# A change to a kernel

A Trainium2 kernel in raw Bass. Each change is traced through the code before it is run; then its result is given, and at the end why.

## The inputs

From the reference program:

~~~python
D_MODEL = 1024
BATCH = 1
SEQ = 256
DEPTH = 2
N_MIXERS = 2
ROPE_THETA = 500000.0
ROT_DIM = 16
Q_BLOCK = 128
NORM_EPS = 1e-6
NEG_INF = -1e30
DA_HEAD_DIM = 64
DA_V_DIM = 2 * DA_HEAD_DIM
DA_HEADS = D_MODEL // DA_V_DIM
NSA_HEAD_DIM = 64
NSA_HEADS = D_MODEL // NSA_HEAD_DIM
NSA_KV_GROUPS = 2
NSA_HEADS_PER_GROUP = NSA_HEADS // NSA_KV_GROUPS
NSA_CMP_BLOCK = 32
NSA_CMP_STRIDE = 16
NSA_CMP_HIDDEN = 4 * NSA_HEAD_DIM
NSA_SEL_BLOCK = 64
NSA_TOP_N = 16
NSA_WINDOW = 512
NSA_FORCE = 1e4
NSA_IN_DIM = NSA_HEADS * NSA_HEAD_DIM + 6 * NSA_KV_GROUPS * NSA_HEAD_DIM + 3 * NSA_HEADS
MOE_GROUPS = 4
MOE_EXPERTS_PER_GROUP = 8
MOE_EXPERTS = MOE_GROUPS * MOE_EXPERTS_PER_GROUP
MOE_TOP_K = 2
MOE_HIDDEN = D_MODEL // 4
HEAD_DIM = 64
D_MIX = D_MODEL
GROUP_W = D_MIX // 4
N_HEADS_A = GROUP_W // HEAD_DIM
N_HEADS_B = GROUP_W // HEAD_DIM
N_GROUPS_C = 4
N_GROUPS_D = 4
MOBA_BLOCK = 256
MOBA_TOPK = 3
QBLOCK = 128
ROPE_DIM = HEAD_DIM // 4
SGU_CHUNK = 128
D_FF = 2816
def setup_inputs(seed=0):
    out = dict(first_inputs(seed))
    for name, value in second_inputs(seed + 1).items():
        if name != "x":
            out[name + "_2"] = value
    return out
def setup_inputs(seed=0):
    import zlib
    import numpy as np
    out = dict(_drawn_inputs(seed))
    spreads = {}
    factors = {'diff_lambda': 7.032,
     'diff_subln_g': 4.088,
     'nsa_cmp_pos': 27.484,
     'nsa_cmp_b1': 31.457,
     'moe_b_group': 22.791,
     'moe_b_expert': 22.981,
     'b_forget_2': 64.0,
     'sgu_ln_g_2': 8.0,
     'sgu_ln_b_2': 31.315,
     'sgu_b_2': 3.593,
     'conv_b_2': 6.704,
     'pool_scale_2': 3.676}
    for name, (base, spread) in spreads.items():
        noise = np.random.default_rng([zlib.crc32(name.encode()), seed]).standard_normal(out[name].shape)
        drawn = base * np.exp(spread * noise) if base else spread * noise
        out[name] = __import__('jax').numpy.asarray(drawn.astype(out[name].dtype))
    for name, factor in factors.items():
        out[name] = (out[name] * factor).astype(out[name].dtype)
    return out
~~~

## The kernel

This version passes the check below. Parts that the changes do not touch are left out, as marked.

~~~python
from contextlib import ExitStack
import numpy as np
import concourse.bass as bass
from concourse import mybir
SEQ, D, P = 256, 1024, 128
NT, NC = SEQ // P, D // P
ROT = 8
EXPERTS, GROUPS, PER_GROUP, HID = 32, 4, 8, 256
FF = 2816
FF_GROUPS = FF // HID
NSA_IN, IN2 = 1840, 2308
CMP_N = 15
ROT_EPS, LN_EPS = 1e-6, 1e-5
ALPHA = 4.0 ** 0.25
LAMBDA_INIT = 0.2
NEG = -1e30
SLOTS, UNIT = 3, 2048
HALF = UNIT // 2
C_ID, C_TRI, C_ONE, C_MASK, C_EVEN = 0, 128, 256, 384, 512
C_CB, C_C01, C_R4, C_R32, C_INV = 640, 670, 700, 704, 736
C_COS, C_SIN, C_REP, C_BLK, C_PICK, C_BAND, C_END = 744, 760, 776, 904, 912, 928, 2976
R_ADAB, R_NG, R_C, R_SUB, R_B1, R_PS, R_SB, R_END = 0, 48, 80, 88, 89, 93, 97, 105
N_ADA = 0
FIRST = 8
N_IN = {"a0": FIRST, "a1": FIRST + 16 + 96}
N_OUT = {"a0": FIRST + 12, "a1": N_IN["a1"] + 12}
N_CMP = N_IN["a1"] + 6
N_EXP = {"m0": FIRST + 16, "m1": N_OUT["a1"] + 4}
# ... lines 29 to 35 left out
COUNT = {"m0": EXPERTS, "m1": EXPERTS, "f0": FF_GROUPS, "f1": FF_GROUPS}
# ... lines 37 to 45 left out
def unit_up(tag, e, part, later=False):
    return N_EXP[tag] + (3 * e + part - 1 if e >= 1 or later else part)
def unit_down(tag, e):
    return N_EXP[tag] + 4 + 3 * e - (2 if e == COUNT[tag] - 1 else 0)
def halves(n):
    return 2 * (n - FIRST) + 2
def recurring():
    att = {"a0": 16, "a1": 32, "s0": 8, "s1": 8}
    units = {"a0": 8, "a1": 32, "s0": 8, "s1": 8}
    subs = ("a0", "m0", "a1", "m1", "s0", "f0", "s1", "f1")
    lns = ("first", "ln1_0", "ln2_0", "ln1_1", "ln2_1")
# ... lines 57 to 71 left out
    for kind in ("taps", "taps_gate", "conv", "conv_value"):
        r[kind] = {"f0": FF_GROUPS, "f1": FF_GROUPS}
    for kind in ("tap1", "tap2"):
# ... lines 75 to 87 stand in the diff
    parts = name.split("_")
    for n in range(1, len(parts)):
        tag, kind = "_".join(parts[:n]), "_".join(parts[n:])
        if kind in RECUR and tag in RECUR[kind]:
            return tag, kind
    return None, name
# ... lines 94 to 130 left out
def build(nc, A, out):
    f32, i32 = mybir.dt.float32, mybir.dt.int32
    ACT, ALU = mybir.ActivationFunctionType, mybir.AluOpType
    X = mybir.AxisListType.X
    ds = bass.ds
    with ExitStack() as ctx:
        sems = {}
        def S(name):
            name = split(name)[1]
            if name not in sems:
                sems[name] = ctx.enter_context(nc.semaphore(name))
            return sems[name]
        def nth(name, n):
            tag, kind = split(name)
            if kind == "a1_hidden_done":
                return S("halves_used"), halves(N_CMP + 2 * n - 1)
            if kind.endswith("_in_done"):
                return S("halves_used"), halves(unit_in(kind[:2], n - 1))
            if kind.endswith("_out_done"):
                return S("halves_used"), halves(N_OUT[kind[:2]] + n - 1)
            if tag is None:
                return S(name), n
            order = list(RECUR[kind])
            return S(name), n + sum(RECUR[kind][t] for t in order[:order.index(tag)])
        def sb(name, shape, dt=f32):
            return ctx.enter_context(nc.sbuf_tensor(name, shape, dt))
        ring = sb("ring", [P, SLOTS, UNIT])
        cst = sb("cst", [P, C_BAND])
        x = sb("x", [P, NT, D])
        xn = sb("xn", [P, NT, D])
# ... lines 161 to 170 left out
        gbc = sb("gbc", [P, 2, D])
# ... lines 172 to 177 left out
        ahi, alo = sb("ahi", [P, 2, 512], fr), sb("alo", [P, 2, 512], fr)
# ... lines 179 to 183 left out
        rows = sb("rows", [P, 3, P])
# ... lines 185 to 192 left out
        sm = sb("sm", [P, 64])
# ... lines 194 to 201 left out
        sub_squares = [rows[:, 0:2, :].rearrange("p a n -> p (a n)"), lamt[:, :, :].rearrange("p a n -> p (a n)")]
        sub_squares += [rs[:, 4 * i:4 * i + 4, :].rearrange("p a n -> p (a n)") for i in range(2)]
# ... lines 204 to 210 stand in the diff
        bfor = sb("bfor", [P, 4])
        pw = sb("pw", [P, 2, 64])
# ... lines 213 to 233 left out
        cvc = acc[:, 5120:5296].rearrange("p (w n) -> p w n", w=4)
# ... lines 235 to 240 stand in the diff
            return bank[b][:, :].rearrange("p (c n) -> p c n", c=2)
        def slot(n):
            return ring[:, n % SLOTS, :]
        def half(n, h):
            b = (2 * n + h) % 4
            return whi[:, b, :], wlo[:, b, :]
        def landed(eng, n, more=0):
            eng.wait_ge(*nth(f"weights_landed{n % SLOTS}", 16 * (n // SLOTS + 1) + 32 * more))
        def used(eng, n, more=0):
            eng.wait_ge(S("halves_used"), halves(n) + 12 * more)
# ... lines 251 to 256 left out
            def sync(self):
                self.eng.wait_ge(self.sem, self.n)
# ... lines 259 to 356 left out
        def _(pool_eng):
            g = pool_eng
            def aux(name, dst, src):
                g.dma_start(dst, src).then_inc(S(name), 16)
# ... lines 361 to 364 left out
            g.memset(rows[:, :, :], 0.0).then_inc(S("rows_clear"), 1)
# ... lines 366 to 373 left out
            aux("rows_landed", ra[R_PS:R_PS + 4, :], A["pool_scale_2"].rearrange("l (c p) -> (l c) p", p=P))
            aux("rows_landed", ra[R_SB:R_SB + 8, :], A["sgu_b_2"].rearrange("l g t -> (l g) t"))
# ... lines 376 to 381 stand in the diff
            aux("lam_landed", lamt[:, :, :].rearrange("p a b -> p (a b)"),
# ... lines 383 to 402 left out
            for q in range(32):
# ... lines 404 to 410 left out
                k, part = divmod(q, 4)
                at = UNIT + part * HALF
# ... lines 413 to 419 left out
            with g.Fori(0, 15) as i:
                for q in range(4):
# ... lines 422 to 428 stand in the diff
            aux("cmpw_landed", cw2[:, :, 64:128], A["nsa_cmp_w2"][0, 0].rearrange("(c p) n -> p c n", p=P))
            aux("cmpw_landed", cw2[:, :, 128:192], A["nsa_cmp_w2"][0, 1].rearrange("(c p) n -> p c n", p=P))
# ... lines 431 to 435 left out
            for l in range(2):
                if l == 0:
                    g.wait_ge(*nth("first_done", 1))
# ... lines 439 to 450 left out
                g.wait_ge(*nth(f"ln1_{l}_done", 1))
# ... lines 452 to 457 left out
        def _(pe):
            def mm(o, l, r, start=True, stop=True):
                return pe.matmul(o, l, r, start=start, stop=stop, skip_group_check=True)
            def columns(first, n, tag):
                for i in range(first, first + n):
                    last = pe.transpose(bank[7][:, i * P:i * P + P], rows[:, i, :], ident)
                last.then_inc(S(tag), 1)
            def mod_columns(vectors, b):
                for v in vectors:
                    for c in range(NC):
                        at = v * D + c * P
                        last = mm(bank[b][:, v * 8 + c:v * 8 + c + 1], acc[:, at:at + P], ones[:, 0:1])
                last.then_inc(S("modc_ready"), 1)
            def mod_gates(b):
                for n, v in enumerate((2, 5)):
# ... lines 473 to 479 stand in the diff
                            if c == 0:
# ... lines 481 to 491 stand in the diff
                if out_of is None:
# ... lines 493 to 495 left out
                else:
# ... lines 497 to 502 stand in the diff
                        for k in range(ks):
                            first = h == 0 and t == 0 and k == 0
# ... lines 505 to 507 left out
                            mm(o, xh, Wh[:, k, :], start=first)
                            mm(o, xh, Wl[:, k, :], start=False)
# ... lines 510 to 516 stand in the diff
                for i, (view, c) in enumerate(sources):
# ... lines 518 to 525 left out
            def attend(tag, after=None):
# ... lines 527 to 552 left out
                def values(u):
# ... lines 554 to 562 left out
                    if tag == "a1" and U["w"] == 1:
                        g_ = U["h"] // 8
                        if u == 1:
                            pe.wait_ge(*nth("cmp_ready", 2))
# ... lines 567 to 575 left out
            def experts(tag):
                count = COUNT[tag]
                def up(e, i=0):
                    for part in range(2):
# ... lines 580 to 585 stand in the diff
                                for k in range(4):
# ... lines 587 to 591 left out
                            last.then_inc(S("halves_used"), 1)
                def down(e, i=0, start=False):
                    n = unit_down(tag, e)
                    pe.wait_ge(*nth(f"{tag}_aT", i * 2 + e + 1))
                    for c in range(2):
                        split_ready(n, c, i)
                        Wh, Wl = half(n, c)
                        for t in range(NT):
                            a = slice(c * SEQ + t * P, c * SEQ + t * P + P)
                            for j in range(2):
                                o, w = bank[2 * t + j][:, :], slice(j * 512, (j + 1) * 512)
                                mm(o, ahi[:, e % 2, a], Wh[:, w], start=start and c == 0)
                                mm(o, ahi[:, e % 2, a], Wl[:, w], start=False)
                                last = mm(o, alo[:, e % 2, a], Wh[:, w], start=False)
                        last.then_inc(S("halves_used"), 1)
# ... lines 607 to 612 stand in the diff
                                      start=k == 0, stop=k == NC - 1)
# ... lines 614 to 633 left out
                if count % 2:
                    down(count - 3)
                    up(count - 1)
                down(count - 2)
# ... lines 638 to 654 stand in the diff
            head_transposes("a0", [(z, P * i) for i in range(16)])
# ... lines 656 to 667 left out
            for u in range(8):
                last = mm(pair(u // 2)[:, u % 2, :], ident[0:8, u:u + 1].broadcast_to([8, P]), cbT[0:8, :])
# ... lines 670 to 681 stand in the diff
            pe.wait_ge(*nth("a1_z", 4))
            for v in range(2):
                for g_ in range(2):
                    for tp in range(2):
                        for t in range(NT):
                            c = 1024 + v * 128 + g_ * 64
                            at = (v * 2 + g_) * 128 + t * 64
# ... lines 689 to 692 left out
            for v in range(2):
                pe.wait_ge(*nth("blk_ready", v + 1))
                o = bank[1 + 2 * v][0:30, 0:HID]
                for m in range(4):
                    n, h = N_CMP + 2 * v + m // 2, m % 2
                    split_ready(n, h)
                    Wh, Wl = (w.rearrange("p (k n) -> p k n", k=4) for w in half(n, h))
# ... lines 700 to 704 left out
                    last.then_inc(S("halves_used"), 1)
# ... lines 706 to 732 left out
            for t in range(NT):
                for h in range(16):
                    r = slice(64 * (h % 2), 64 * (h % 2) + 64)
                    at = (t * 8 + h // 2) * 16
# ... lines 737 to 740 left out
            for g_ in range(2):
                for t in range(NT):
                    last = pe.transpose(bank[5][:, g_ * 256 + t * P:g_ * 256 + t * P + P],
                                        pc[:, t, 8 * g_:8 * g_ + 8, :].rearrange("p h n -> p (h n)"), ident)
            last.then_inc(S("pc_turned"), 1)
# ... lines 746 to 758 stand in the diff
                for g_ in range(4):
                    last = pe.transpose(bank[3][:, g_ * P:(g_ + 1) * P], sgw[:, g_, :], ident)
# ... lines 761 to 767 left out
                mm(bank[1][0:4, P:SEQ], fox[:, 3, 4:8], tri, start=False).then_inc(S("cum_done"), 1)
                pe.wait_ge(*nth(f"{tag}_z", 10))
                for g_ in range(4):
                    o = bank[0][64 * (g_ % 2):64 * (g_ % 2) + 64, (g_ // 2) * SEQ:(g_ // 2 + 1) * SEQ]
                    for t in range(NT):
                        at = (t * 4 + g_) * SEQ
# ... lines 774 to 783 left out
                for t in range(NT):
                    for g_ in range(4):
                        at = t * SEQ + g_ * 64
# ... lines 787 to 796 left out
                head_transposes(tag, [(z, c) for c in (0, 128, 256, 384, 768, 896, 1024, 1152)])
# ... lines 798 to 814 stand in the diff
                act.activation(sm[:, at + n:at + 2 * n], sm[:, at:at + n], ACT.Sqrt).then_inc(S(f"{tag}_rstd"), 1)
            def hT_copy(tag, scale=None, bias=None):
                for c in (0, 1, 4, 5):
                    act.wait_ge(*nth(f"{tag}_xT", c // 2 + 1))
                    kw = {} if scale is None else dict(scale=scale[:, c:c + 1], bias=bias[:, c:c + 1])
                    f = ACT.Copy if scale is None else ACT.Identity
                    act.activation(hT[:, c, :], pair(4 + c // 2)[:, c % 2, :], f, **kw)\
                       .then_inc(S(f"{tag}_hT_act"), 1)
            def split(n, more=0):
                landed(act, n, more)
                for h in range(2):
                    if n >= FIRST + 2:
                        act.wait_ge(S("halves_used"), halves(n - 2) - 1 + h + 12 * more)
                    act.activation(half(n, h)[0], slot(n)[:, h * HALF:(h + 1) * HALF], ACT.Copy)\
                       .then_inc(S("high_parts"), 1)
            def z_copy(tag, j):
# ... lines 831 to 833 left out
                act.activation(z[:, :, c:c + w], pair(4 + j % 4)[:, :, 0:w], ACT.Copy).then_inc(S(f"{tag}_z"), 1)
# ... lines 835 to 842 left out
            def out_splits(tag):
                for j in range(4):
                    split(N_OUT[tag] + j + 2)
# ... lines 846 to 853 left out
            def attend(tag):
                jobs, units, ends = attention(tag)
                unit_of = {j: n for n, u in enumerate(units) for j in u["jobs"]}
                for j in range(len(jobs) + (5 if tag == "a0" else 3)):
# ... lines 858 to 873 left out
                    if tag == "a0" and j - 4 in ends:
                        u = ends[j - 4]
                        act.wait_ge(*nth("a0_o", u + 1))
                        act.activation(sub_squares[u], oT[:, u, :], ACT.Square).then_inc(S("sub_sq"), 1)
            def experts(tag):
                count = COUNT[tag]
                def silu(e, i=0, wait=True):
                    used(act, unit_up(tag, e, 1), i)
                    if wait:
                        act.wait_ge(*nth(f"{tag}_aT", i * 2 + e - 1))
                    src = bank[4 + 2 * (e % 2)][:, :]
                    if tag[0] == "f":
# ... lines 886 to 891 left out
                        src = cvt[:, e % 2, 0:2, :].rearrange("p c n -> p (c n)")
                    act.activation(sil[:, e % 2, :], src, ACT.Silu).then_inc(S(f"{tag}_silu"), 1)
# ... lines 894 to 897 left out
                first = N_EXP[tag]
# ... lines 899 to 916 left out
            act.activation(sm[:, 12:14], sm[:, 10:12], ACT.Exp).then_inc(S("lam_exp"), 1)
            act.wait_ge(*nth("angles", 1))
# ... lines 919 to 926 stand in the diff
# ... lines 927 to 930 left out
# ... lines 931 to 939 stand in the diff
            def route(l):
                act.wait_ge(*nth("route_diff", l + 1))
                act.activation(rs[:, 6, 0:8], rs[:, 5, 0:8], ACT.Exp).then_inc(S("route_exp"), 1)
# ... lines 943 to 950 stand in the diff
# ... lines 951 to 956 left out
            for v in range(2):
# ... lines 958 to 960 left out
                act.activation(hraw[0:30, v, :], bank[1 + 2 * v][0:30, 0:HID], ACT.Copy).then_inc(S("hid_raw"), 1)
            for v in range(2):
                act.wait_ge(*nth("hid_turned", v + 1))
                for c in range(2):
                    at = R_B1 + 2 * v + c
# ... lines 966 to 975 left out
# ... lines 976 to 997 stand in the diff
# ... lines 998 to 1005 left out
                act.activation(sm[:, 40:48], sm[:, 32:40], ACT.Sqrt).then_inc(S("sg_rstd"), 1)
# ... lines 1007 to 1009 left out
# ... lines 1010 to 1016 stand in the diff
        @block.vector
        def _(dve):
            ch = Chain(dve, "dve_chain")
            TT, TS, STT = dve.tensor_tensor, dve.tensor_scalar, dve.scalar_tensor_tensor
            def ts(o, a, s1, op0, s2=None, op1=None):
                if op1 is None:
                    return TS(out=o, in0=a, scalar1=s1, scalar2=None, op0=op0)
# ... lines 1024 to 1039 stand in the diff
                    src = pair(4 + c // 2)[:, c % 2, :]
                    if scale is None:
                        ins = dve.tensor_copy(hT[:, c, :], src)
                    else:
                        ins = ts(hT[:, c, :], src, scale[:, c:c + 1], ALU.mult,
                                 bias[:, c:c + 1], ALU.add)
                    ins.then_inc(S(f"{tag}_hT_dve"), 1)
            def split(n, more=0):
                for h in range(2):
                    dve.wait_ge(S("high_parts"), halves(n) - 1 + h + 12 * more)
                    hi, lo = half(n, h)
                    TT(lo, slot(n)[:, h * HALF:(h + 1) * HALF], hi.bitcast(f32), ALU.subtract)\
                        .then_inc(S("halves_split"), 1)
# ... lines 1053 to 1055 left out
            def hT_low(tag):
                for b in range(4):
                    dve.wait_ge(*nth(f"{tag}_hi", b + 1))
                    c = slice(2 * b, 2 * b + 2)
                    TT(hlo[:, c, :], hT[:, c, :], hhi[:, c, :].bitcast(f32), ALU.subtract)\
                        .then_inc(S(f"{tag}_lo"), 1)
            def mod_columns(l, turn, sublayers, b):
# ... lines 1063 to 1068 left out
                for s_ in sublayers:
                    at = R_NG + (2 * l + s_) * NC
# ... lines 1071 to 1098 left out
            def rotate(tag, spans, tables, units=()):
# ... lines 1100 to 1120 left out
                dve.tensor_copy(sm[:, 62:63], sm[:, 4:5]).then_inc(S(f"{tag}_roped"), 1)
            def attend(tag):
                jobs, units, ends = attention(tag)
                J = len(jobs)
                for j in range(J + 5):
# ... lines 1126 to 1161 left out
                    if j - 4 in ends and units[ends[j - 4]]["last"]:
                        u = ends[j - 4]
# ... lines 1164 to 1170 stand in the diff
                    dve.wait_ge(*nth(f"{tag}_out_done", j + 1))
# ... lines 1172 to 1183 stand in the diff
                lv = bank[6][:, 0:128].rearrange("p (t n) -> p t n", t=NT)[:, :, 0:36]
# ... lines 1185 to 1212 left out
                TT(rs[:, 5, 8:10], rs[:, 9, 8:10], rs[:, 9, 4:6], ALU.subtract).then_inc(S("route_diff"), 1)
# ... lines 1214 to 1222 left out
            def combine_rows(l):
# ... lines 1224 to 1226 left out
                dve.tensor_copy(cbT[:, :], bank[0][0:32, 0:SEQ]).then_inc(S("combine_rows_ready"), 1)
            def experts(tag):
# ... lines 1229 to 1273 left out
                def ada1(u, turn, block):
                    if tag != "m0":
                        return
                    for k in range(4):
# ... lines 1278 to 1294 left out
                        if k % 2:
                            dve.tensor_copy(sm[:, 50:51], adaw[:, b, 1, 0:1]).then_inc(S("ada1_used"), 1)
# ... lines 1297 to 1302 left out
                first = N_EXP[tag]
# ... lines 1304 to 1323 left out
                for e in (count - 2, count - 1):
                    if unit_down(tag, e) + 2 < N_END:
# ... lines 1326 to 1366 stand in the diff
                ch(TT(rt[:, n, 0:64], lamt[:, 2 * n, :], lamt[:, 2 * n + 1, :], ALU.mult))
# ... lines 1368 to 1371 left out
            dve.wait_ge(*nth("const_landed", 16))
# ... lines 1373 to 1394 left out
            ts(rope[:, 2:4, :], rope[:, 2:4, :], lim, ALU.min, -lim, ALU.max).then_inc(S("angles"), 1)
            dve.wait_ge(*nth("lam_exp", 1))
            step(TT(sm[:, 14:15], sm[:, 13:14], sm[:, 12:13], ALU.subtract))
            step(ts(sm[:, 14:15], sm[:, 14:15], LAMBDA_INIT, ALU.subtract))
# ... lines 1399 to 1404 stand in the diff
            for k in range(NC):
# ... lines 1406 to 1409 left out
                else:
                    dve.wait_ge(S("ada0_done"), k)
# ... lines 1412 to 1418 stand in the diff
            for k in range(9):
# ... lines 1420 to 1440 left out
            for b in range(4):
                dve.wait_ge(*nth("sub_spread", b + 1))
# ... lines 1443 to 1455 stand in the diff
            u = N_IN["a1"]
# ... lines 1457 to 1459 left out
            for w in range(2):
                for g_ in range(2):
                    src = z[:, :, 1280 + 256 * w + 64 * g_:1344 + 256 * w + 64 * g_]
# ... lines 1463 to 1500 left out
            for par in range(2):
                src = bank[4 + par][:, 0:256].rearrange("p (t h n) -> p t h n", t=NT, h=8)
# ... lines 1503 to 1521 left out
            ch.sync()
# ... lines 1523 to 1546 stand in the diff
                step(TT(fox[:, 0, :].rearrange("p (t h) -> p t h", t=NT), z[:, :, 1536:1540],
                        bfor[:, :].unsqueeze(1).broadcast_to([P, NT, 4]), ALU.add))
                stt(fox[:, 1, :], fox[:, 0, :], -1.0, fox[:, 0, :], ALU.mult, ALU.max).then_inc(S("absf"), 1)
                dve.wait_ge(*nth("ln1p", l + 1))
                step(ts(fox[:, 0, :], fox[:, 0, :], 0.0, ALU.min))
                TT(fox[:, 3, :], fox[:, 0, :], fox[:, 2, :], ALU.subtract).then_inc(S("logf_ready"), 1)
# ... lines 1553 to 1574 left out
                dve.reciprocal(sm[:, 32:40], sm[:, 24:32]).then_inc(S("sg_var"), 1)
# ... lines 1576 to 1584 left out
                for g_ in range(4):
                    at = R_SB + 4 * l + g_
# ... lines 1587 to 1593 left out
                for c in range(2):
                    at = R_PS + 2 * l + c
# ... lines 1596 to 1600 left out
                for j in range(4):
                    split(N_OUT[tag] + j + 2)
# ... lines 1603 to 1614 stand in the diff
    from concourse.bass_utils import run_bass_kernel_spmd as _run
# ... lines 1616 to 1629 left out
~~~

## The check

Each version is built for the chip and then run in the instruction-level simulator with its race detector on. The run must end, and the outputs must be finite and agree with the reference within bounds. A version can fail by a data race, a semaphore race, a deadlock, NaN or inf, wrong values, a read of memory that it has not written, or a refusal by the build. The simulator fills memory that was never written with NaN and refuses most reads of bytes that still belong to an earlier tile. The race detector takes semaphore waits and drains, with what follows from them, as order. Queue order serves between TensorE's matmuls and transposes, except in the row-tile case below; on another engine it does not order a compute instruction's write after an earlier compute instruction's read, whatever the distance. It also counts as data races, when nothing orders them, two engines on one PSUM bank and 32-partition quadrant, reads included; two matmuls from different row tiles of one tiling mode into one bank and quadrant; and two Pool instructions in which different Q7 cores both read or both write the same 16 partitions, the cores being counted from each operand's start partition. A wait on an engine's compute instruction covers its earlier compute instructions. Most reads of SBUF or PSUM bytes last written under another tensor's name are refused, padding included.

## Change 1, to the kernel above

~~~diff
--- before.py
+++ after.py
@@ -75,13 +75,15 @@
         r[kind] = {"f0": 4 * FF_GROUPS, "f1": 4 * FF_GROUPS}
     for kind in ("hi", "lo"):
         r[kind] = {t: 4 for t in ("a0", "oa0", "m0", "a1", "oa1", "m1", "s0", "os0", "f0", "s1", "os1", "f1")}
-    r["xn"] = {t: NT for t in subs[:4]}
-    r["x_done"] = {t: 1 for t in subs[:4]}
-    r["ssq"] = {t: 1 for t in subs[:4] + lns[:1]}
+    norms = ("a0", "m0", "a1", "m1", "first")
+    r["diag"] = {t: NT for t in norms}
+    r["x_part"] = {t: 4 for t in norms[1:]}
+    r["ssq"] = {"a0": 2, "m0": 8, "a1": 4, "m1": 8, "first": 4}
     for kind in ("var", "rstd"):
         r[kind] = {t: 1 for t in subs[:4] + lns}
-    r["tile"] = {t: NT for t in lns}
-    r["done"] = {t: 1 for t in lns}
+    r["tile"] = {t: NT for t in lns[1:]}
+    r["down_tile"] = {t: 1 for t in COUNT}
+    r["done"] = {t: 1 for t in lns if t != "ln2_1"}
     return r
 RECUR = recurring()
 def split(name):
@@ -204,7 +206,10 @@
         sub_squares += [xn[:, 0, SEQ * i:SEQ * i + SEQ] for i in range(4)]
         cbT = sb("cbT", [32, SEQ])
         gate = sb("gate", [P, NT, 48])
-        stat = sb("stat", [P, NT, 2, 6])
+        stat = sb("stat", [P, NT, 4, 6])
+        ssq = sb("ssq", [P, NT, 4])
+        diag = sb("diag", [P, NT, P])
+        colC = sb("colC", [P, 88])
         mv = sb("mv", [P, NT, 2])
         fox = sb("fox", [P, 4, 8])
         cum = sb("cum", [4, 2, SEQ])
@@ -235,6 +240,8 @@
         cvcur = acc[:, 5296:5328].rearrange("p (b w n) -> p b w n", b=2, w=4)
         bank = [ctx.enter_context(nc.psum_tensor(f"bank{i}", [P, 512], f32)) for i in range(8)]
         scratch = nc.dram_tensor("combine_rows", (2, EXPERTS * SEQ), f32, kind="Internal").ap()
+        norm_columns_of = {"s0": (colC[:, 72:80], colC[:, 80:88]), "s1": (colC[:, 40:48], colC[:, 56:64]),
+                           "f0": (colC[:, 8:16], colC[:, 24:32]), "f1": (colC[:, 16:24], colC[:, 32:40])}
         ident, ones = cst[:, C_ID:C_ID + P], cst[:, C_ONE:C_ONE + P]
         tri, maskb = cst[:, C_TRI:C_TRI + P], cst[:, C_MASK:C_MASK + P]
         def pair(b):
@@ -376,6 +383,10 @@
             aux("rows_landed", rows[0:48, 1, :], A["ada_b"][1].rearrange("(c p) -> c p", p=P))
             aux("rows_landed", rows[48:80, 1, :],
                 A["nsa_cmp_pos"][0].rearrange("v (j t) d -> (v j) (t d)", t=2))
+            for n, v in enumerate(("ln1_g_2", "ln1_b_2", "ln2_g_2", "ln2_b_2")):
+                at = 8 + 16 * n
+                aux("rows_landed", rows[at:at + 16, 2, :], A[v].rearrange("l (c p) -> (l c) p", p=P))
+            aux("rows_landed", rows[72:80, 2, :], A["final_g"].rearrange("(c p) -> c p", p=P))
             aux("x_landed", x[:, :, :], A["x"][0].rearrange("(t p) n -> p t n", p=P))
             for t in range(NT):
                 aux("pos_landed", posi[:, t:t + 1], A["positions"][0, t * P:(t + 1) * P].rearrange("(p o) -> p o", o=1))
@@ -422,7 +433,7 @@
                     g.wait_ge(S("ada1_used"), i * 4 + (q + 3))
                     aux(f"ada1_landed{q % 2}", adaw[:, q % 2], layer1[:, 2 * q:2 * q + 2, ds(i * 384, 384)])
             router(1)
-            g.wait_ge(*nth("m0_x_done", 1))
+            g.wait_ge(*nth("a1_x_part", 4))
             gates(1)
             g.wait_ge(*nth("mod_done", 2))
             aux("cmpw_landed", cw2[:, :, 0:64], A["nsa_cmp_w2"][0, 0].rearrange("(c p) n -> p c n", p=P))
@@ -473,7 +484,7 @@
                     for h in range(2):
                         last = mm(bank[b + 2 * n + h][:, :], ones, acc[:, v * D + h * 512:v * D + h * 512 + 512])
                 last.then_inc(S("modg_ready"), 1)
-            def transposes(tag, src, ready):
+            def transposes(tag, ready):
                 for b in range(4):
                     for c in (2 * b, 2 * b + 1):
                         for t in range(NT):
@@ -481,11 +492,12 @@
                                 pe.wait_ge(*nth(ready, t + 1))
                             if c == 6 and t == 0 and tag == "a0":
                                 pe.wait_ge(*nth("ng_ready", 1))
-                            last = pe.transpose(bank[4 + b][:, (c % 2) * 256 + t * P:(c % 2) * 256 + t * P + P],
-                                                src[:, t, c * P:(c + 1) * P], ident)
+                            o = bank[4 + b][:, (c % 2) * 256 + t * P:(c % 2) * 256 + t * P + P]
+                            v = x[:, t, c * P:(c + 1) * P]
+                            last = mm(o, v, diag[:, t, :]) if "diag" in ready else pe.transpose(o, v, ident)
                     last.then_inc(S(f"{tag}_xT"), 1)
-            def hT_ready(tag):
-                pe.wait_ge(*nth(f"{tag}_lo", 4))
+            def hT_ready(tag, h):
+                pe.wait_ge(*nth(f"{tag}_lo", 2 * h + 2))
             def split_ready(n, h, more=0):
                 pe.wait_ge(S("halves_split"), halves(n) - 1 + h + 12 * more)
             def project(tag, j, n=None, out_of=None):
@@ -497,6 +509,8 @@
                     w, n, b = 256, N_OUT[tag] + j, 4 + j
                 ks = 4 if w == 256 else 8
                 for h in range(2 if w == 256 else 1):
+                    if j == 0:
+                        hT_ready("o" + tag if out_of else tag, h)
                     split_ready(n, h if w == 256 else 1)
                     Wh, Wl = (v[:, 0:ks * w].rearrange("p (k n) -> p k n", k=ks) for v in half(n, h))
                     for t in range(NT):
@@ -510,7 +524,6 @@
                             last = mm(o, xl, Wh[:, k, :], start=False)
                     last.then_inc(S("halves_used"), 1 if w == 256 else 2)
             def project_out(tag):
-                pe.wait_ge(*nth(f"o{tag}_lo", 4))
                 for j in range(4):
                     project(tag, j, out_of=True)
             def head_transposes(tag, sources):
@@ -580,6 +593,8 @@
                         n = unit_up(tag, e, part)
                         b = 4 + 2 * (e % 2) + part
                         for h in range(2):
+                            if e == part == 0:
+                                hT_ready(tag, h)
                             split_ready(n, h, i)
                             Wh, Wl = (v.rearrange("p (k n) -> p k n", k=4) for v in half(n, h))
                             for c in range(2):
@@ -607,6 +622,8 @@
                 if tag[0] == "m":
                     l = int(tag[1])
                     pe.wait_ge(*nth("router_landed", 7 * 16 * (l + 1)))
+                    pe.wait_ge(*nth(f"{tag}_hT_act", 4))
+                    pe.wait_ge(*nth(f"{tag}_hT_dve", 4))
                     for t in range(NT):
                         for k in range(NC):
                             last = mm(bank[6][:, t * 64:t * 64 + 36], hT[:, k, t * P:(t + 1) * P], rw[:, k, :],
@@ -638,17 +655,32 @@
                 if tag == "m0":
                     pe.wait_ge(*nth("ada1_done", 16))
                     mod_columns((0, 1, 3, 4), 4)
-                down(count - 1)
+                e, n = count - 1, unit_down(tag, count - 1)
+                pe.wait_ge(*nth(f"{tag}_aT", count))
+                for t in range(NT):
+                    for c in range(2):
+                        if t == 0:
+                            split_ready(n, c)
+                        Wh, Wl = half(n, c)
+                        a = slice(c * SEQ + t * P, c * SEQ + t * P + P)
+                        for j in range(2):
+                            o, w = bank[2 * t + j][:, :], slice(j * 512, (j + 1) * 512)
+                            mm(o, ahi[:, e % 2, a], Wh[:, w], start=False)
+                            mm(o, ahi[:, e % 2, a], Wl[:, w], start=False)
+                            last = mm(o, alo[:, e % 2, a], Wh[:, w], start=False)
+                        if t == 1:
+                            last.then_inc(S("halves_used"), 1)
+                        elif c == 1:
+                            last.then_inc(S(f"{tag}_down_tile"), 1)
             pe.wait_ge(*nth("rowc_landed", 16))
             pe.wait_ge(*nth("const_landed", 16))
             pe.transpose(bank[6][:, 0:NC], rows[0:NC, 2, :], ident[0:NC, 0:NC]).then_inc(S("c_turned"), 1)
-            pe.wait_ge(*nth("rows_landed", 8 * 16))
-            columns(0, 2, "cols_turned")
+            pe.wait_ge(*nth("rows_landed", 13 * 16))
+            columns(0, 3, "cols_turned")
             pe.wait_ge(*nth("mask_ready", 1))
             pe.wait_ge(*nth("ada0_done", NC))
             mod_columns((0, 1), 7)
-            transposes("a0", xn, "a0_xn")
-            hT_ready("a0")
+            transposes("a0", "a0_diag")
             for j in range(12):
                 project("a0", j)
             pe.wait_ge(*nth("a0_roped", 1))
@@ -670,12 +702,10 @@
                 if u % 2:
                     last.then_inc(S("sub_spread"), 1)
             project_out("a0")
-            transposes("m0", xn, "m0_xn")
-            hT_ready("m0")
+            transposes("m0", "m0_diag")
             experts("m0")
-            transposes("a1", xn, "a1_xn")
+            transposes("a1", "a1_diag")
             mod_gates(0)
-            hT_ready("a1")
             for j in range(4):
                 project("a1", j)
             project("a1", 4)
@@ -746,13 +776,11 @@
             pe.wait_ge(*nth("cmp_ready", 1))
             attend("a1")
             project_out("a1")
-            transposes("m1", xn, "m1_xn")
-            hT_ready("m1")
+            transposes("m1", "m1_diag")
             experts("m1")
             for l in range(2):
                 tag, ffn = f"s{l}", f"f{l}"
-                transposes(tag, x, "first_tile" if l == 0 else "ln2_0_tile")
-                hT_ready(tag)
+                transposes(tag, "first_diag" if l == 0 else "ln2_0_tile")
                 for j in range(10):
                     project(tag, j)
                 pe.wait_ge(*nth("mix_landed", 6 * 16 * (l + 1)))
@@ -798,17 +826,32 @@
                 pe.wait_ge(*nth(f"{tag}_qk", 4))
                 attend(tag)
                 project_out(tag)
-                transposes(ffn, x, f"ln1_{l}_tile")
-                hT_ready(ffn)
+                transposes(ffn, f"ln1_{l}_tile")
                 experts(ffn)
         @block.scalar
         def _(act):
             ch = Chain(act, "act_chain")
-            def norm(tag):
+            def square(tag, t, part, lo, hi):
+                act.activation(xn[:, t, lo:hi], x[:, t, lo:hi], ACT.Square, accum_out=ssq[:, t, part:part + 1])\
+                    .then_inc(S(f"{tag}_ssq"), 1)
+            def root_table():
+                ch.sync()
+                ch(act.activation(sm[:, 51:52], cst[:, C_ONE:C_ONE + 1], ACT.Sqrt))
+            def norm_columns(mixer, tag):
+                for j in range(4):
+                    split(N_OUT[mixer] + j + 2)
+                    if j == 3:
+                        root_table()
+                    act.wait_ge(*nth(f"{tag}_x_part", j + 1))
+                    for t in range(NT):
+                        square(tag, t, j, 256 * j, 256 * j + 256)
+                root(tag)
+            def norm_tiles(tag):
+                root_table()
                 for t in range(NT):
-                    ch(act.activation(xn[:, t, :], x[:, t, :], ACT.Square, accum_out=sm[:, t:t + 1]))
-                ch.sync()
-                act.activation(sm[:, 6:8], sm[:, 0:2], ACT.Copy).then_inc(S(f"{tag}_ssq"), 1)
+                    for h in range(2):
+                        act.wait_ge(*nth(f"{tag}_x_part", 2 * t + h + 1))
+                        square(tag, t, h, 512 * h, 512 * h + 512)
                 root(tag)
             def root(tag, at=2, n=2):
                 act.wait_ge(*nth(f"{tag}_var", 1))
@@ -919,8 +962,12 @@
             act.activation(rope[:, 0:2, :], rope[:, 2:4, :], ACT.Sin).then_inc(S("rope_ready"), 1)
             split(FIRST)
             split(FIRST + 1)
+            act.wait_ge(*nth("const_landed", 16))
+            root_table()
             act.wait_ge(*nth("x_landed", 16))
-            norm("a0")
+            for t in range(NT):
+                square("a0", t, 0, 0, D)
+            root("a0")
             act.wait_ge(*nth("ng_ready", 1))
             hT_copy("a0", ng[:, 0, :], modc[:, 0:8])
             hT_high("a0")
@@ -931,9 +978,7 @@
             act.wait_ge(*nth("sub_var", 1))
             act.activation(cbT[0:8, :], cbT[0:8, :], ACT.Sqrt).then_inc(S("sub_rstd"), 1)
             hT_high("oa0")
-            out_splits("a0")
-            act.wait_ge(*nth("a0_x_done", 1))
-            norm("m0")
+            norm_columns("a0", "m0")
             act.wait_ge(*nth("ng_ready", 2))
             hT_copy("m0", ng[:, 1, :], modc[:, 24:32])
             hT_high("m0")
@@ -943,8 +988,7 @@
                 act.activation(rs[:, 6, 8:10], rs[:, 5, 8:10], ACT.Exp).then_inc(S("route_exp"), 1)
             route(0)
             experts_m("m0")
-            act.wait_ge(*nth("m0_x_done", 1))
-            norm("a1")
+            norm_tiles("a1")
             act.wait_ge(*nth("ng_ready", 3))
             hT_copy("a1", ng[:, 0, :], modc[:, 0:8])
             hT_high("a1")
@@ -976,22 +1020,19 @@
             act.wait_ge(*nth("pc_turned", 1))
             act.activation(pcT[:, :, :], pair(5)[:, :, :], ACT.Copy).then_inc(S("cmp_ready"), 1)
             act.wait_ge(*nth("cmp_ready", 1))
-            act.activation(sm[:, 20:21], sm[:, 0:1], ACT.Copy).then_inc(S("cmp_ready"), 1)
+            act.activation(sm[:, 20:21], sm[:, 4:5], ACT.Copy).then_inc(S("cmp_ready"), 1)
             attend("a1")
             act.wait_ge(*nth("a1_o", 8))
             hT_high("oa1")
-            out_splits("a1")
-            act.wait_ge(*nth("a1_x_done", 1))
-            norm("m1")
+            norm_columns("a1", "m1")
             hT_copy("m1", ng[:, 1, :], modc[:, 24:32])
             hT_high("m1")
             route(1)
             experts_m("m1")
-            act.wait_ge(*nth("m1_x_done", 1))
-            norm("first")
+            norm_tiles("first")
             for l in range(2):
                 tag, ffn = f"s{l}", f"f{l}"
-                hT_copy(tag)
+                hT_copy(tag, *norm_columns_of[tag])
                 hT_high(tag)
                 for j in range(10):
                     z_copy(tag, j)
@@ -1010,7 +1051,7 @@
                 hT_high("o" + tag)
                 out_splits(tag)
                 root(f"ln1_{l}")
-                hT_copy(ffn)
+                hT_copy(ffn, *norm_columns_of[ffn])
                 hT_high(ffn)
                 experts_f(ffn)
                 root(f"ln2_{l}")
@@ -1024,16 +1065,16 @@
                 return TS(out=o, in0=a, scalar1=s1, scalar2=s2, op0=op0, op1=op1)
             def stt(o, a, s, b, op0, op1):
                 return STT(out=o, in0=a, scalar=s, in1=b, op0=op0, op1=op1)
-            def norm(tag):
-                dve.wait_ge(*nth(f"{tag}_ssq", 1))
+            def norm(tag, parts):
+                dve.wait_ge(*nth(f"{tag}_ssq", RECUR["ssq"][tag]))
+                ch(dve.tensor_reduce(out=sm[:, 6:8], in_=ssq[:, :, 0:parts], axis=X, op=ALU.add))
+                ch.sync()
                 ch(ts(sm[:, 2:4], sm[:, 6:8], 1.0 / D, ALU.mult, ROT_EPS, ALU.add))
                 ch.sync()
                 dve.reciprocal(sm[:, 2:4], sm[:, 2:4]).then_inc(S(f"{tag}_var"), 1)
                 dve.wait_ge(*nth(f"{tag}_rstd", 1))
-            def norm_x(tag):
-                norm(tag)
                 for t in range(NT):
-                    ts(xn[:, t, :], x[:, t, :], sm[:, 4 + t:5 + t], ALU.mult).then_inc(S(f"{tag}_xn"), 1)
+                    ts(diag[:, t, :], ident, sm[:, 4 + t:5 + t], ALU.mult).then_inc(S(f"{tag}_diag"), 1)
             def hT_copy(tag, scale=None, bias=None):
                 for c in (2, 3, 6, 7):
                     dve.wait_ge(*nth(f"{tag}_xT", c // 2 + 1))
@@ -1164,7 +1205,7 @@
                         G = units[u]["group"]
                         dve.wait_ge(*nth(f"{tag}_pv", u + 1))
                         dve.tensor_copy(oT[:, G, :], bank[6 + G % 2][:, 0:SEQ]).then_inc(S(f"{tag}_o"), 1)
-            def gated_residual(tag, n):
+            def gated_residual(tag, n, following):
                 hT_low("o" + tag)
                 for j in range(4):
                     split(N_OUT[tag] + j + 2)
@@ -1172,12 +1213,8 @@
                     gv = gbc[:, n, 256 * j:256 * j + 256].unsqueeze(1).broadcast_to([P, NT, 256])
                     ch(TT(xn[:, :, 256 * j:256 * j + 256], pair(4 + j)[:, :, :], gv, ALU.mult))
                     ch.sync()
-                    ins = TT(x[:, :, 256 * j:256 * j + 256], x[:, :, 256 * j:256 * j + 256],
-                             xn[:, :, 256 * j:256 * j + 256], ALU.add)
-                    if j < 3:
-                        ch(ins)
-                ins.then_inc(S(f"{tag}_x_done"), 1)
-                dve.wait_ge(*nth(f"{tag}_x_done", 1))
+                    TT(x[:, :, 256 * j:256 * j + 256], x[:, :, 256 * j:256 * j + 256],
+                       xn[:, :, 256 * j:256 * j + 256], ALU.add).then_inc(S(f"{following}_x_part"), 1)
             def route(l):
                 dve.wait_ge(*nth("logits_done", l + 1))
                 dve.wait_ge(*nth("router_landed", 7 * 16 * (l + 1)))
@@ -1326,41 +1363,61 @@
                         split(unit_down(tag, e) + 2)
                 if tag == "m0":
                     mod_columns(1, 3, (0, 1), 4)
-                used(dve, unit_down(tag, count - 1))
+                following = {"m0": "a1", "m1": "first"}.get(tag)
                 for t in range(NT):
+                    if t == 0:
+                        dve.wait_ge(*nth(f"{tag}_down_tile", 1))
+                    else:
+                        used(dve, unit_down(tag, count - 1))
                     for h in range(2):
-                        v = (xn if tag[0] == "m" else x)[:, t, h * 512:(h + 1) * 512]
+                        cols = slice(h * 512, (h + 1) * 512)
                         if tag[0] == "m":
-                            ch(TT(v, bank[2 * t + h][:, :], gbc[:, 1, h * 512:(h + 1) * 512], ALU.mult))
+                            ch(TT(xn[:, t, cols], bank[2 * t + h][:, :], gbc[:, 1, cols], ALU.mult))
+                            ch.sync()
+                            TT(x[:, t, cols], x[:, t, cols], xn[:, t, cols], ALU.add)\
+                                .then_inc(S(f"{following}_x_part"), 1)
                         else:
-                            ch(stt(v, v, ALPHA, bank[2 * t + h][:, :], ALU.mult, ALU.add))
-                ch.sync()
-                if tag[0] == "m":
-                    TT(x[:, :, :], x[:, :, :], xn[:, :, :], ALU.add).then_inc(S(f"{tag}_x_done"), 1)
-                    dve.wait_ge(*nth(f"{tag}_x_done", 1))
+                            ch(stt(x[:, t, cols], x[:, t, cols], ALPHA, bank[2 * t + h][:, :], ALU.mult, ALU.add))
+                            ch.sync()
+                            ch(dve.bn_stats(out=stat[:, t, h, :], in_=x[:, t, cols]))
             experts_m = experts_f = experts
-            def layer_norm(tag, l):
+            def layer_norm(tag, l, parts):
                 name = f"{tag}_{l}"
-                for t in range(NT):
-                    for h in range(2):
-                        ch(dve.bn_stats(out=stat[:, t, h, :], in_=x[:, t, h * 512:(h + 1) * 512]))
                 ch.sync()
                 for t in range(NT):
-                    ch(dve.bn_aggr(out=mv[:, t, :], in_=stat[:, t, :, :]))
+                    ch(dve.bn_aggr(out=mv[:, t, :], in_=stat[:, t, 0:parts, :]))
                 ch.sync()
                 ch(ts(sm[:, 2:4], mv[:, :, 1], LN_EPS, ALU.add))
                 ch.sync()
                 dve.reciprocal(sm[:, 2:4], sm[:, 2:4]).then_inc(S(f"{name}_var"), 1)
                 dve.wait_ge(*nth(f"{name}_rstd", 1))
-                dve.wait_ge(*nth(f"{tag}{l}_landed", 32))
                 for t in range(NT):
                     v = x[:, t, :]
-                    ch(ts(v, v, mv[:, t, 0:1], ALU.subtract, sm[:, 4 + t:5 + t], ALU.mult))
+                    ins = ts(v, v, mv[:, t, 0:1], ALU.subtract, sm[:, 4 + t:5 + t], ALU.mult)
+                    if name != "ln2_1":
+                        ins.then_inc(S(f"{name}_tile"), 1)
+                    else:
+                        ch(ins)
+                        ch.sync()
+                        dve.wait_ge(*nth(f"{tag}{l}_landed", 32))
+                        ch(TT(v, v, gbc[:, 0, :], ALU.mult))
+                        ch.sync()
+                        TT(v, v, gbc[:, 1, :], ALU.add).then_inc(S(f"{name}_tile"), 1)
+            def gain(tag, l):
+                if tag == "first":
+                    dve.wait_ge(*nth("s0_xT", 4))
+                    dve.wait_ge(*nth("final_landed", 16))
+                    for t in range(NT):
+                        ch(stt(x[:, t, :], x[:, t, :], sm[:, 4 + t:5 + t], gbc[:, 0, :], ALU.mult, ALU.mult))
                     ch.sync()
-                    ch(TT(v, v, gbc[:, 0, :], ALU.mult))
+                    dve.tensor_copy(sm[:, 61:62], sm[:, 4:5]).then_inc(S("first_done"), 1)
+                    return
+                name = f"{tag}_{l}"
+                dve.wait_ge(*nth(f"f{l}_xT" if tag == "ln1" else f"s{l + 1}_xT", 4))
+                dve.wait_ge(*nth(f"{tag}{l}_landed", 32))
+                for op, n in ((ALU.mult, 0), (ALU.add, 1)):
+                    ch(TT(x[:, :, :], x[:, :, :], gbc[:, n, :].unsqueeze(1).broadcast_to([P, NT, D]), op))
                     ch.sync()
-                    TT(v, v, gbc[:, 1, :], ALU.add).then_inc(S(f"{name}_tile"), 1)
-                dve.wait_ge(*nth(f"{name}_tile", 2))
                 dve.tensor_copy(sm[:, 60:61], sm[:, 4:5]).then_inc(S(f"{name}_done"), 1)
             dve.wait_ge(*nth("lam_landed", 16))
             for n in range(2):
@@ -1399,6 +1456,7 @@
             dve.wait_ge(*nth("cols_turned", 1))
             ch(dve.tensor_copy(colA[:, :], bank[7][:, 0:R_END]))
             ch(dve.tensor_copy(colB[:, :], bank[7][:, P:P + 80]))
+            ch(dve.tensor_copy(colC[:, :], bank[7][:, 2 * P:2 * P + 88]))
             ch.sync()
             step(ts(colA[:, R_SUB:R_SUB + 1], colA[:, R_SUB:R_SUB + 1], 1.0 - LAMBDA_INIT, ALU.mult))
             dve.wait_ge(*nth("csil_ready", 1))
@@ -1412,7 +1470,7 @@
                     ins = stt(o, slot(k), csil[:, k:k + 1], o, ALU.mult, ALU.add)
                 ins.then_inc(S("ada0_done"), 1)
             splits(FIRST, FIRST + 1)
-            norm_x("a0")
+            norm("a0", 1)
             mod_columns(0, 1, (0,), 7)
             hT_copy("a0", ng[:, 0, :], modc[:, 0:8])
             hT_low("a0")
@@ -1443,13 +1501,13 @@
                 v = oT[:, 2 * b:2 * b + 2, :]
                 stt(v, v, colA[:, R_SUB:R_SUB + 1], pair(b)[:, :, :], ALU.mult, ALU.mult)\
                     .then_inc(S("a0_oT"), 1)
-            gated_residual("a0", 0)
-            norm_x("m0")
+            gated_residual("a0", 0, "m0")
+            norm("m0", 4)
             hT_copy("m0", ng[:, 1, :], modc[:, 24:32])
             hT_low("m0")
             route(0)
             experts_m("m0")
-            norm_x("a1")
+            norm("a1", 2)
             hT_copy("a1", ng[:, 0, :], modc[:, 0:8])
             hT_low("a1")
             mod_gates(1, 0)
@@ -1523,24 +1581,19 @@
             TT(pcm, pcm, cms[:, 3, :].unsqueeze(2).broadcast_to([P, 32, CMP_N]), ALU.mult)\
                 .then_inc(S("pc_ready"), 1)
             attend("a1")
-            gated_residual("a1", 0)
-            norm_x("m1")
+            gated_residual("a1", 0, "m1")
+            norm("m1", 4)
             hT_copy("m1", ng[:, 1, :], modc[:, 24:32])
             hT_low("m1")
             route(1)
             experts_m("m1")
-            norm("first")
-            dve.wait_ge(*nth("final_landed", 16))
-            for t in range(NT):
-                stt(x[:, t, :], x[:, t, :], sm[:, 4 + t:5 + t], gbc[:, 0, :], ALU.mult, ALU.mult)\
-                    .then_inc(S("first_tile"), 1)
-            dve.wait_ge(*nth("first_tile", 2))
-            dve.tensor_copy(sm[:, 61:62], sm[:, 4:5]).then_inc(S("first_done"), 1)
+            norm("first", 2)
             tables2 = [cst[:, c:c + 16].rearrange("p (t d) -> p t d", t=NT) for c in (C_COS, C_SIN)]
             for l in range(2):
                 tag, ffn = f"s{l}", f"f{l}"
-                hT_copy(tag)
+                hT_copy(tag, *norm_columns_of[tag])
                 hT_low(tag)
+                gain("first" if l == 0 else "ln2", 0)
                 splits(N_IN[tag] + 2, N_IN[tag] + 11)
                 dve.wait_ge(*nth(f"{tag}_z", 10))
                 dve.wait_ge(*nth("mix_landed", 6 * 16 * (l + 1)))
@@ -1603,12 +1656,15 @@
                     dve.wait_ge(*nth(f"{tag}_out_done", j + 1))
                     v = x[:, :, 256 * j:256 * j + 256]
                     ch(stt(v, v, ALPHA, pair(4 + j)[:, :, :], ALU.mult, ALU.add))
-                ch.sync()
-                layer_norm("ln1", l)
-                hT_copy(ffn)
+                    ch.sync()
+                    for t in range(NT):
+                        ch(dve.bn_stats(out=stat[:, t, j, :], in_=v[:, t, :]))
+                layer_norm("ln1", l, 4)
+                hT_copy(ffn, *norm_columns_of[ffn])
                 hT_low(ffn)
+                gain("ln1", l)
                 experts_f(ffn)
-                layer_norm("ln2", l)
+                layer_norm("ln2", l, 2)
 _UNUSED = ()
 def kernel(**inputs):
     import concourse.bacc as _bacc
~~~

### Trace

1. Hunks in order.
   - `recurring()`: drops kinds `xn` and `x_done`. Adds `diag` (2 each), `x_part` (4 each for m0, a1, m1, first) and `down_tile`. `ssq` becomes 2/8/4/8/4, `tile` loses `first`, `done` loses `ln2_1`.
   - Buffers: `stat` widened to 4 parts; new `ssq`, `diag`, `colC`; table `norm_columns_of`.
   - Pool: five more `rows_landed` DMAs into `rows[8:80, 2, :]`; `gates(1)` waits `a1_x_part`.
   - PE: `transposes` reads `x`, with a matmul by `diag` for RMS tags. `hT_ready` takes a half and moves into `project` and `up`. The router gets hT waits. The last `down` goes tile by tile. `columns(0, 3)`.
   - ACT: squares in parts, `root_table`, `norm_columns`, `norm_tiles`.
   - DVE: `norm` reduces `ssq` and writes `diag`. `gated_residual` signals per part. The expert tail is per tile with `bn_stats`. `layer_norm` is split from `gain`.

2. Is the `colC` layout right? Rows start at 8+16n: ln1_g 8-23, ln1_b 24-39, ln2_g 40-55, ln2_b 56-71, final_g 72-79. Entries: f0 is 8/24, f1 is 16/32, s1 (ln2, layer 0) is 40/56, s0 is 72 with bias 80:88. Rows 80-87 hold zeros from `g.memset(rows[:, :, :], 0.0)`. The third transpose lands in bank 7 columns 256-383 and the copy takes 88 of them. The count is 8+5=13, matching `13 * 16`. The DVE copies before `ada0_done`, for which PE waits before `mod_columns((0, 1), 7)`. All agree.

3. Is `mm(o, v, diag)` the same value? out = lhsT.T @ rhs, with x[tokens, 128] transposed times diag(rstd): column p is scaled by its token's rstd. Both operands are fp32 in SBUF, output is 128 fp32 columns in PSUM. Each region is written once with start=True, so a cleared zero region loses no sum; the Trainium skill's PSUM page says first_mm clears bits, not data. `ident` and `sm[:, 4+t]` are ready: const landed earlier, and `rstd` is waited.

4. Is x ready when PE reads it? PE waits only on `a0_diag`. That follows DVE's `a0_ssq` ≥ 2, which follows ACT's `x_landed`. For m0, `m0_ssq` asks for 2+8=10, which needs all four `x_part`; the DVE's x writes are also earlier instructions than `diag`. Covered.

5. `ssq` by hand. a0: two squares, total 2. m0: j=0..3, t=0..1, total 10. a1: t and h, total 14. m1: 22. first: 26. `norm` waits `RECUR["ssq"][tag]` above the prefix, giving the same totals. Parts reduced are 1, 4, 2, 4, 2, each fully written. Rewriting `ssq` for m0 follows `m0_x_part`, after the DVE's a0 reduce was synced.

6. Can ACT's square into `xn` hit the DVE? DVE writes xn columns 256j, `ch.sync()`, adds into x, signals. ACT then writes those same columns, while DVE moves on to columns 256(j+1). In the expert tail, (t, h) blocks are likewise disjoint. The next DVE write of a block comes after the `ssq` wait. `sub_squares` in `xn[:, 0]` come after ACT's wait on `a0_var`, which follows the a0 squares. No overlap remains.

7. Deadlock in `norm_columns`? ACT does split(N_OUT+2), then waits `x_part` 1. DVE needs the high parts of the same split and `out_done` 1. PE project 0 needs N_OUT+0, split earlier. At j=1, PE project 1 uses N_OUT+1, also split already. At j=2, PE needs N_OUT+2, split by ACT at j=0 before its wait. At j=3 the need is N_OUT+3, from j=1. No cycle.

8. Does the half-sized `hT_ready` let PE run early? For h=0 it waits lo ≥ 2, chunks 0-3, matching ks=4; h=1 waits 4. A narrow unit with ks=8 would use only h=0, but the guard is j == 0, so this matters only if the narrow unit comes first. The width lines are left out. Bank 4 is overwritten on this wait: ACT's copies out of banks 4 and 6 all precede its `hi` writes, and DVE's precede `hT_low`, so lo ≥ 2 covers every earlier reader.

9. The router reads hT and writes bank 6 before any lo wait. Added are waits on `hT_act` 4 and `hT_dve` 4; all eight chunks are written and bank 6 is read out. `up` at e=0, part 0 waits itself, and part 1 follows it.

10. Last `down`: t=0 runs c=0,1 and signals `down_tile`; t=1 signals `halves_used` at c=0 and c=1, so two in total, as before. Both halves stay live until t=1 uses them, and later splits wait on those increments. DVE reads banks 0-1 while PE writes 2-3: different banks. For t=1 the DVE waits `used(...)`. The aT wait `count` equals e+1. `down_tile` order m0, m1, f0, f1 is also time order.

11. `gates(1)`: `a1_x_part` 4 means value 8, the last DVE add of m0, after all `gbc` reads of that sublayer. As strong as the removed `m0_x_done`.

12. Gains. `gain("first")` waits `s0_xT` 4 before changing x, and `sm[:, 4:6]` is not rewritten until `ln1_0`. ln1 waits `f{l}_xT`, ln2_0 waits `s1_xT`. Pool's `gbc` reload waits `first_done` and `ln1_l_done`, issued after the reads. Besides s1_xT, `gain("ln2", 0)` needs only ln20_landed, which follows `ln1_0_done`. No cycle. ln2_1 applies gain and bias inside `layer_norm`, signalling per tile. The output store's wait and the wait before final_g's load are left out; nothing printed shows a stale name.

13. `bn_stats`: ln1 has four parts of 256 columns, ln2 two of 512, all parts equal in count. Each x update is followed by `ch.sync()` before its stats, and `layer_norm` syncs before `bn_aggr`. `stat` rewriting follows synced aggregates.

14. `sm[:, 20:21]` now copies `sm[:, 4:5]`, which the a1 root wrote; `sm[:, 0:1]` no longer has a writer. `sm[:, 51:52]` is a new scratch cell with a chain sync before each write; no other printed line uses it. Growth is about 1.5 KiB (diag 1024, colC 352, stat 96, ssq 32 bytes); the total cannot be formed.

15. Weighing: no printed line yields a fault. The riskiest new access is PE overwriting bank 4 after only half of the low parts. It is closed by `pe.wait_ge(*nth(f"{tag}_lo", 2 * h + 2))`, because all hT copies precede the first `lo`. The residual risk is in left-out waits on removed or recounted names. The forecast is a pass.

Verdict before the run: it passes the check (chance of passing: 77 in 100).

### Result

The version passed the check.

## Why change 1 passed

A near version read memory that it had not written, or went out of bounds:

~~~text
RuntimeError: Attempt to read data for sbuf tensor sm (id: 33) accessed memory that's uninitialized
~~~

From that version to this one:

~~~diff
--- before.py
+++ after.py
@@ -1021,5 +1021,5 @@
             act.activation(pcT[:, :, :], pair(5)[:, :, :], ACT.Copy).then_inc(S("cmp_ready"), 1)
             act.wait_ge(*nth("cmp_ready", 1))
-            act.activation(sm[:, 20:21], sm[:, 0:1], ACT.Copy).then_inc(S("cmp_ready"), 1)
+            act.activation(sm[:, 20:21], sm[:, 4:5], ACT.Copy).then_inc(S("cmp_ready"), 1)
             attend("a1")
             act.wait_ge(*nth("a1_o", 8))
~~~

The easiest break was a reader left behind by the move of the square sums. Before the change ACT's `norm` filled `sm[:, t:t+1]` through `accum_out`, so `sm[:, 0:1]` was written long before the small copy that raises `cmp_ready`. Now `square` accumulates into `ssq[:, t, part:part + 1]`, and no printed line writes `sm[:, 0:1]`.

The near version kept `act.activation(sm[:, 20:21], sm[:, 0:1], ACT.Copy)` and was refused for reading uninitialized bytes of `sm`. The message names no column, but that source is the only difference between the two versions.

This version copies `sm[:, 4:5]`. In `root`, with `at=2, n=2`, ACT writes `sm[:, 4:6]`, and has done so for a0, m0 and a1 by then. The a1 write is also ordered before the copy: DVE waits for `a1_rstd` before making `diag`, PE needs `a1_diag` for the transposes, and ACT waits for their `a1_xT` increments. No printed line reads `sm[:, 20:21]`, so the copy appears to serve only its semaphore.

The deciding rule, that most reads of never-written memory fail, this copy's among them, comes from the check and the message.

On a chip. No chip run of this version is shown, and a pass in the simulator leaves that open.

The trace in hindsight. The forecast was right. Step 14 decided it: it saw that `sm[:, 0:1]` lost its writer and that `sm[:, 4:5]` is written by the a1 root. Recounted: `ssq` totals 2, 10, 14, 22, 26; 13 `rows_landed` DMAs; growth 1024 + 352 + 96 + 32 = 1504 bytes. Step 15 named the bank 4 overwrite as the riskiest access; the near version broke at step 14's place instead. The pass settles, for the simulator, step 8's left-out width lines, and step 12's left-out store and `final_g` waits.

To carry over. When a change moves an accumulator into a new tensor, look for every remaining reader of the old columns, including small copies whose value is unused and which only raise a semaphore.
